# A change to a kernel

A Trainium2 kernel in raw Bass. Each change is traced through the code before it is run; then its result is given, and at the end why.

## The inputs

From the reference program:

~~~python
D_MODEL = 1024
BATCH = 1
SEQ = 256
DEPTH = 1
HEAD_DIM = 64
N_HEADS_MOBA = 8
N_HEADS_SB = 8
D_MOBA = N_HEADS_MOBA * HEAD_DIM
D_SB = N_HEADS_SB * HEAD_DIM
D_MIX = D_MOBA + D_SB
MOBA_BLOCK = 256
MOBA_TOPK = 3
MOBA_Q_CHUNK = 128
SB_Q_BLOCK = 128
REL_BUCKETS = 32
REL_MAX_DIST = 128
PEER_HEADS = 8
PEER_N_KEYS = 128
PEER_N_EXPERTS = PEER_N_KEYS * PEER_N_KEYS
PEER_D_KEY = 256
PEER_TOPK = 16
PEER_TOKEN_CHUNK = 128
PLE_DIM = 256
EPS = 1e-6
kernel_name = "hybrid_moba_stickbreak_peer_layer"
_drawn_inputs = setup_inputs
def setup_inputs(seed: int = 0) -> dict:
    key = jax.random.key(seed)
    ks = jax.random.split(key, 20)
    f = jnp.float32
    nrm = lambda k, shape, s: jax.random.normal(k, shape, f) * s
    gain = lambda k, shape: 1.0 + 0.05 * jax.random.normal(k, shape, f)
    return {
        "x": nrm(ks[0], (BATCH, SEQ, D_MODEL), 1.0),
        "p": nrm(ks[1], (DEPTH, BATCH, SEQ, PLE_DIM), 1.0),
        "rel_bias": nrm(ks[2], (REL_BUCKETS, N_HEADS_MOBA), 0.5),
        "attn_norm": gain(ks[3], (DEPTH, D_MODEL)),
        "w_in": nrm(ks[4], (DEPTH, D_MODEL, 3 * D_MIX), D_MODEL ** -0.5),
        "q_norm": gain(ks[5], (DEPTH, HEAD_DIM)),
        "k_norm": gain(ks[6], (DEPTH, HEAD_DIM)),
        "out_norm_moba": gain(ks[7], (DEPTH, D_MOBA)),
        "out_norm_sb": gain(ks[8], (DEPTH, D_SB)),
        "w_out": nrm(ks[9], (DEPTH, D_MIX, D_MODEL), D_MIX ** -0.5),
        "ffn_norm": gain(ks[10], (DEPTH, D_MODEL)),
        "peer_query": nrm(ks[11], (DEPTH, D_MODEL, PEER_HEADS, PEER_D_KEY), D_MODEL ** -0.5),
        "peer_sub_keys": nrm(ks[12], (DEPTH, 2, PEER_N_KEYS, PEER_D_KEY // 2), (PEER_D_KEY // 2) ** -0.5),
        "peer_u": nrm(ks[13], (DEPTH, PEER_N_EXPERTS, D_MODEL), D_MODEL ** -0.5),
        "peer_v": nrm(ks[14], (DEPTH, PEER_N_EXPERTS, D_MODEL), PEER_HEADS ** -0.5),
        "ple_norm": gain(ks[15], (DEPTH, D_MODEL)),
        "w_ple_gate": nrm(ks[16], (DEPTH, D_MODEL, D_MODEL), D_MODEL ** -0.5),
        "w_ple": nrm(ks[17], (DEPTH, PLE_DIM, D_MODEL), PLE_DIM ** -0.5),
    }
def setup_inputs(seed=0):
    import zlib
    import numpy as np
    out = dict(_drawn_inputs(seed))
    spreads = {}
    factors = {'ple_norm': 8.0}
    for name, (base, spread) in spreads.items():
        noise = np.random.default_rng([zlib.crc32(name.encode()), seed]).standard_normal(out[name].shape)
        drawn = base * np.exp(spread * noise) if base else spread * noise
        out[name] = __import__('jax').numpy.asarray(drawn.astype(out[name].dtype))
    for name, factor in factors.items():
        out[name] = (out[name] * factor).astype(out[name].dtype)
    return out
~~~

## The kernel

This version passes the check below. Parts that the changes do not touch are left out, as marked.

~~~python
from contextlib import ExitStack
import numpy as np
import concourse.bass as bass
from concourse import mybir
P = 128
SEQ = 256
D = 1024
DC = D // P
TT = SEQ // P
HD = 64
NH = 8
REL = 32
N_KEYS = 128
TOPK = 16
PH = 8
# ... lines 16 to 19 left out
GW = 512
RING = 4
LEAD = 2
FIRST = 64
# ... lines 24 to 26 left out
EXP_AT = 52
PICKS_AT = 56
# ... lines 29 to 37 left out
OUT0, QUERY0, N_GROUPS = 6, 8, 12
def layer_program(nc, x, p_t, rel_bias, bucket_onehot, consts, gains, qk_gain, w_in, w_out, w_query,
                  subkeys_t, u_chunks, v_chunks, w_gate, w_ple, out):
    f32, f32r, u32 = mybir.dt.float32, mybir.dt.float32r, mybir.dt.uint32
    ALU, ACT, AX = mybir.AluOpType, mybir.ActivationFunctionType, mybir.AxisListType
    ctx = ExitStack()
    with ctx:
# ... lines 45 to 50 left out
        ZONE = at
        BIG = ZONE + 4 * 13312
        assert BIG + 4 * P * SEQ <= nc.sbuf_usable_end
        def tile(name, shape, offset, dt=f32):
            return nc.alloc_sbuf_tensor_at(name, shape, dt, offset=offset)
        h = tile("h", [P, TT, D], where["h"])
        xt_hi = tile("xt_hi", [P, DC, SEQ], where["xt_hi"], f32r)
        xt_lo = tile("xt_lo", [P, DC, SEQ], where["xt_lo"], f32r)
        cst = tile("cst", [P, 5, P], where["cst"])
        gain = tile("gain", [P, 4, DC], where["gains"])
# ... lines 61 to 64 left out
        w_raw = tile("w_raw", [P, 2, DC, GW], BIG)
        w_hi = tile("w_hi", [P, 2, DC, GW], BIG + 4 * 8192, f32r)
        w_lo = tile("w_lo", [P, 2, DC, GW], BIG + 4 * 16384, f32r)
# ... lines 68 to 75 left out
        slots = tile("slots", [P, N_KEYS, SEQ], BIG)
# ... lines 77 to 100 left out
        s0 = tile("s0", [P, NH, P], ZONE)
        s1 = tile("s1", [P, NH, SEQ], ZONE + 4 * 1024)
# ... lines 103 to 115 left out
        late = tile("late", [P, RING, SEQ], ZONE + 4 * 6144)
        g_hi = tile("g_hi", [P, 2, SEQ], ZONE + 4 * 6144, f32r)
        g_lo = tile("g_lo", [P, 2, SEQ], ZONE + 4 * 6656, f32r)
        t_hi = tile("t_hi", [P, RING, D], ZONE + 4 * 7168, f32r)
        o = ZONE + 4 * 11264
        pick_t = tile("pick_t", [P, 3, SEQ], o); o += 4 * 768
        sk = tile("sk", [P, 2, N_KEYS], o); o += 4 * 256
        pick = tile("pick", [P, TT, 2, P], o); o += 4 * 512
        gate = tile("gate", [P, TT, PH, TOPK], o); o += 4 * 256
        assert o <= BIG
        bank = [ctx.enter_context(nc.psum_tensor(f"bank{b}", [P, 512], f32)) for b in range(8)]
        table = nc.dram_tensor("bias_table", (NH, TAB), f32, kind="Internal")
        def xt_half(k, c):
            return half(c // 2 + (4 if k == 2 else 0), c % 2)
        def end_t(tt, c):
            return bank[2 * tt + c // 4][:, P * (c % 4):P * (c % 4 + 1)]
        def out_bank(g, part, tt):
            return [4, 6, 0, 2][2 * g + part] + tt
        def half(b, j):
            return bank[b][:, 256 * j:256 * (j + 1)]
        def sem(name):
            return ctx.enter_context(nc.semaphore(name))
        small_loaded, tab_loaded = sem("small_loaded"), sem("tab_loaded")
        x_loaded = [sem(f"x_loaded{tt}") for tt in range(TT)]
        tab_made, tab_copied = sem("tab_made"), sem("tab_copied")
        tab_stored, bias_loaded = sem("tab_stored"), sem("bias_loaded")
# ... lines 142 to 149 stand in the diff
        squares_done, mean_ready, root_ready = sem("squares_done"), sem("mean_ready"), sem("root_ready")
        xs_ready, xt_done, xt_hi_ready, xt_lo_ready = (sem("xs_ready"), sem("xt_done"), sem("xt_hi_ready"),
                                                       sem("xt_lo_ready"))
# ... lines 153 to 157 left out
        qk_done, qk_biased, s_shifted, s_exp = sem("qk_done"), sem("qk_biased"), sem("s_shifted"), sem("s_exp")
# ... lines 159 to 166 left out
        hid_done, gelu_done = sem("hid_done"), sem("gelu_done")
        hit_ready, hit_used = sem("hit_ready"), sem("hit_used")
        hit_eq = sem("hit_eq")
        gate_shifted, gate_exp, picks_ready = sem("gate_shifted"), sem("gate_exp"), sem("picks_ready")
        pick_t_done, pick_t_out = sem("pick_t_done"), sem("pick_t_out")
# ... lines 172 to 181 left out
        end_t_done, end_hi_ready, end_lo_ready, end_rstd_ready = (sem("end_t_done"), sem("end_hi_ready"),
                                                                  sem("end_lo_ready"), sem("end_rstd_ready"))
# ... lines 184 to 187 left out
        v_lo = N_KEYS // RING + 1 - LEAD
        def used(n):
            if n < OUT0:
# ... lines 191 to 199 stand in the diff
            return w_out[n - OUT0] if n < QUERY0 else w_query[n - QUERY0]
        QSS, QRSTD = stats[:, 8:40], stats[:, 40:72]
        MX0, MX1, SUM = stats[:, 72:80], stats[:, 80:88], stats[:, 88:104]
# ... lines 203 to 206 left out
        def _(sp):
            for tt in range(TT):
                sp.dma_start(h[:, tt, :], x[tt * P:(tt + 1) * P, :]).then_inc(x_loaded[tt], 16)
# ... lines 210 to 224 stand in the diff
            sp.wait_ge(tab_stored, 16)
            sp.dma_start(skew[:, :, :], bass.AP(table, 0, [[1, P], [TAB, NH], [1, SEQ]])).then_inc(bias_loaded, 16)
            for n in range(3, N_GROUPS):
                load_group(n)
                if n == 9:
                    sp.wait_ge(spv_out, 2)
                    sp.wait_ge(pv_out, 2)
                    sp.dma_start(sk[:, :, :], subkeys_t).then_inc(sk_loaded, 16)
                    for q in range(RING):
                        sp.dma_start(t_raw[:, q, :], u_chunks[q]).then_inc(t_loaded[q], 16)
            def load_chunk(table, q, n):
                sp.dma_start(t_raw[:, q, :], table[bass.ds(n, 1)].rearrange("o p f -> (o p) f")
                             ).then_inc(t_loaded[q], 16)
            with sp.Fori(1, N_KEYS // RING) as i:
                for q in range(RING):
                    sp.wait_ge(hid_done, RING * i + q - RING + 1)
                    load_chunk(u_chunks, q, RING * i + q)
            for q in range(RING):
                sp.wait_ge(hid_done, N_KEYS - RING + q + 1)
                load_chunk(v_chunks, q, q)
            def v_loads(first, last, gate_weights):
                with sp.Fori(first, last) as i:
                    if gate_weights:
                        sp.dma_start(wg_raw[:, bass.ds(i - first, 1), :].rearrange("p o n -> p (o n)"),
                                     w_gate[:, bass.ds(i - first, 1), :].rearrange("p o n -> p (o n)")
                                     ).then_inc(wg_loaded, 16)
                    for q in range(RING):
                        sp.wait_ge(v_used, RING * i + q - RING + 1)
                        load_chunk(v_chunks, q, RING * i + q)
            v_loads(1, 12, False)
            sp.wait_ge(g_lo_ready, 32)
            v_loads(12, 20, True)
            v_loads(20, 22, False)
            sp.wait_ge(g_lo_ready, 82)
            sp.dma_start(wp_raw[:, :, :], w_ple).then_inc(wp_loaded, 16)
            sp.dma_start(pt_raw[:, :, :], p_t).then_inc(wp_loaded, 16)
            v_loads(22, N_KEYS // RING, False)
            for u, (tt, d0, width, b) in enumerate(END_PARTS):
                sp.wait_ge(y_ready, u + 1)
                sp.dma_start(out[tt * P:(tt + 1) * P, d0:d0 + width], h[:, tt, d0:d0 + width]).then_inc(stored, 16)
            sp.wait_ge(stored, 16 * len(END_PARTS))
        @block.scalar
        def _(act):
            steps = [0]
            def link(ins):
                steps[0] += 1
# ... lines 271 to 277 stand in the diff
            def squares(k, c, tt, src, dump):
                ss = list(norm_stats(k))[0]
                nc.scalar.activation(dump, src, ACT.Square, accum_out=ss[:, c:c + 1]).then_inc(squares_done, 1)
# ... lines 281 to 283 left out
            def transposed_hi(k, b, nth):
                act.wait_ge(xt_done, 4 * k + nth + 1)
                for c in (2 * b, 2 * b + 1):
                    ins = nc.scalar.activation(xt_hi[:, c, :], xt_half(k, c), ACT.Copy, scale=gain[:, k, c:c + 1])
                ins.then_inc(xt_hi_ready, 1)
            def out_of_psum(n):
                act.wait_ge(*used(n))
                b = 4 if n in (Q_M, Q_S) else 6
                for q in range(2):
                    if n in (Q_M, K_M):
                        dst = qk_nat[:, q, NH * n:NH * (n + 1), :].rearrange("p a b -> p (a b)")
# ... lines 295 to 298 left out
            nc.scalar.preload_act_table(ACT.Sqrt)
            for tt in range(TT):
                act.wait_ge(x_loaded[tt], 16)
                squares(0, tt, tt, h[:, tt, :], xs[:, tt, :])
# ... lines 303 to 314 stand in the diff
            split_group(2)
            out_of_psum(K_M)
            for b in range(4):
# ... lines 318 to 320 left out
            split_group(3)
# ... lines 322 to 324 left out
            for b in range(4):
                act.wait_ge(qkt_done, b + 1)
                nc.scalar.activation(qkt_m[:, 2 * b:2 * b + 2, :].rearrange("p a b -> p (a b)"), bank[b][:, :],
                                     ACT.Copy, scale=qkg[:, b // 2:b // 2 + 1]).then_inc(qkt_out, 1)
            split_group(4)
            out_of_psum(K_S)
            split_group(5)
            for e in range(2):
# ... lines 333 to 337 left out
                link(ins)
            nc.scalar.activation(sb_sp[:, 0, :], sb_sp[:, 0, :], ACT.Exp, scale=-1.0)
            link(nc.scalar.activation(sb_sp[:, 1, :], sb_sp[:, 1, :], ACT.Exp, scale=-1.0))
            for e in range(2):
                nc.scalar.activation(sb_sp[:, e, :], sb_sp[:, e, :], ACT.Ln, bias=1.0).then_inc(z_softplus, 1)
            nc.scalar.preload_act_table(ACT.Exp)
            split_group(6)
            split_group(7)
            for e in range(2):
                act.wait_ge(cum_done, e + 1)
                for b in range(3):
                    nc.scalar.activation(sb_w[:, e, 512 * b:512 * (b + 1)], bank[3 * e + b][:, :], ACT.Exp,
# ... lines 350 to 357 stand in the diff
                        act.wait_ge(spv_done, tt + 1)
                        nc.scalar.copy(o_nat[:, tt, 512:1024], bank[6 + tt][:, :]).then_inc(spv_out, 1)
                act.wait_ge(pt_done, b + 1)
# ... lines 361 to 363 left out
            nc.scalar.preload_act_table(ACT.Sqrt)
# ... lines 365 to 374 left out
            act.wait_ge(w_loaded[0], 16 * 4)
            act.wait_ge(*used(OUT0))
            for k in range(2):
                nc.scalar.activation(w_hi[:, 0, 4 * k:4 * k + 4, :], w_raw[:, 0, 4 * k:4 * k + 4, :],
                                     ACT.Copy).then_inc(w8_hi_ready, 1)
# ... lines 380 to 390 left out
            split_group(9)
            def query_part(n):
                act.wait_ge(*used(QUERY0 + n))
# ... lines 394 to 398 left out
            split_group(10)
            query_part(1)
            split_group(11)
            query_part(2)
            def table_hi(q, count):
                act.wait_ge(t_loaded[q % RING], 16 * count)
                nc.scalar.activation(t_hi[:, q % RING, :], t_raw[:, q % RING, :], ACT.Copy).then_inc(t_hi_ready, 1)
            query_part(3)
            for n in range(LEAD):
                table_hi(n, 1)
# ... lines 409 to 413 left out
            def u_steps(first, last):
                with act.Fori(first // RING, last // RING) as i:
                    for q in range(RING):
                        table_hi(q + LEAD, i + 1 + (q + LEAD) // RING)
                        act.wait_ge(hid_done, RING * i + q + 1)
# ... lines 419 to 438 stand in the diff
                nc.scalar.activation(late[:, q, :], bank[4 + q][:, 0:SEQ], ACT.Gelu).then_inc(gelu_done, 1)
            for q in range(RING):
                late_step(q, FIRST // RING, True)
            with act.Fori(FIRST // RING + 1, N_KEYS // RING) as i:
                for q in range(RING):
                    late_step(q, i)
            def gated_hi_of(tt, semaphore):
                t = slice(P * tt, P * (tt + 1))
                nc.scalar.activation(g_hi[:, 0, t], slots[:, 0, t], ACT.Copy).then_inc(semaphore, 1)
            def gated_hi(k, n):
                src = slots[:, bass.ds(n, 1), :].rearrange("p o t -> p (o t)")
                nc.scalar.activation(g_hi[:, k, :], src, ACT.Copy).then_inc(g_hi_ready, 1)
# ... lines 451 to 454 left out
            act.wait_ge(late_used, N_KEYS - FIRST)
            def v_step(q, i, skip=(), first=False):
# ... lines 457 to 460 left out
                if q + LEAD not in skip:
                    table_hi(q + LEAD, i + 1 + (q + LEAD) // RING + N_KEYS // RING)
            def gate_weights_hi(c):
                act.wait_ge(wg_loaded, 16 * DC)
                at = bass.ds(c, 1)
                nc.scalar.activation(wg_hi[:, at, :], wg_raw[:, at, :], ACT.Copy).then_inc(wg_hi_ready, 1)
# ... lines 467 to 475 left out
            for k in range(2):
                nc.scalar.activation(wp_hi[:, k, :], wp_raw[:, k, :], ACT.Copy).then_inc(ple_hi, 1)
                v_steps(23 + k, 24 + k)
            nc.scalar.activation(pt_hi[:, :, :], pt_raw[:, :, :], ACT.Copy).then_inc(ple_hi, 1)
# ... lines 480 to 482 left out
                gate_weights_hi(i - 25)
            for q in range(RING):
                v_step(q, N_KEYS // RING - 1, skip=(RING, RING + 1))
# ... lines 486 to 496 stand in the diff
            root(3, 0, 2)
            nc.scalar.preload_act_table(ACT.Sigmoid)
            act.wait_ge(end_rstd_ready, 1)
# ... lines 500 to 504 left out
        def _(dve):
            steps = [0]
            def link(ins):
                steps[0] += 1
                ins.then_inc(dve_step, 1)
                dve.wait_ge(dve_step, steps[0])
            def split_group(n):
                dve.wait_ge(w_hi_ready, split_count(n))
                nc.vector.tensor_tensor(w_lo[:, n % 2, :, :], w_raw[:, n % 2, :, :],
                                        w_hi[:, n % 2, :, :].bitcast(f32), ALU.subtract).then_inc(w_lo_ready, 1)
            def mean(k, count, first, last, n):
                ss, ms, _ = norm_stats(k)
                dve.wait_ge(squares_done, count)
                nc.vector.tensor_scalar(ms[:, first:last], ss[:, first:last], 1.0 / n, EPS, ALU.mult,
# ... lines 519 to 522 left out
                return nc.vector.reciprocal(rstd[:, first:last], rstd[:, first:last])
            def scaled(k, tt):
                nc.vector.tensor_scalar(xs[:, tt, :], h[:, tt, :], list(norm_stats(k))[2][:, tt:tt + 1], None,
                                        ALU.mult).then_inc(xs_ready, 1)
# ... lines 527 to 549 stand in the diff
                link(nc.vector.tensor_tensor(square[:, :, :], qk_nat[:, tt, :, :], qk_nat[:, tt, :, :], ALU.mult))
                link(nc.vector.tensor_reduce(QSS[:, 16 * tt:16 * tt + 16], square[:, :, :], AX.X, ALU.add))
            nc.vector.tensor_scalar(QSS, QSS, 1.0 / HD, EPS, ALU.mult, ALU.add).then_inc(qk_mean, 1)
            dve.wait_ge(qk_root, 1)
            link(nc.vector.reciprocal(QRSTD, QRSTD))
            for tt in range(TT):
                r = QRSTD[:, 16 * tt:16 * tt + 16].unsqueeze(2).to_broadcast([P, 2 * NH, HD])
                nc.vector.tensor_tensor(qk_nat[:, tt, :, :], qk_nat[:, tt, :, :], r, ALU.mult).then_inc(qk_normed, 1)
            split_group(3)
            split_group(4)
            split_group(5)
# ... lines 561 to 572 left out
            split_group(6)
            value_out(1, 1)
            dve.wait_ge(bias_ready, 4)
            def biased(r, dst, first, n, s_from):
                dve.wait_ge(qk_done, r + 1)
                for e in range(2):
                    a, b = first + e, first + e + 2 * n - 1
                    ins = nc.vector.scalar_tensor_tensor(
# ... lines 581 to 599 stand in the diff
            for tt in range(TT):
                dve.wait_ge(pv_done, tt + 1)
                r = SUM[:, 8 * tt:8 * tt + 8].unsqueeze(2).to_broadcast([P, NH, HD])
                nc.vector.tensor_tensor(o_nat[:, tt, 0:512].rearrange("p (a b) -> p a b", a=NH),
                                        bank[tt][:, :].rearrange("p (a b) -> p a b", a=NH), r,
                                        ALU.mult).then_inc(pv_out, 1)
# ... lines 606 to 608 left out
            link(inverse(1, 3, 0, 4))
            r_out = list(norm_stats(1))[2]
            def projected(g, tt, first_part=None):
                for part in range(2):
                    if first_part:
                        dve.wait_ge(out_done, first_part + part)
                    cols = slice(512 * g, 512 * g + 512)
                    ins = nc.vector.scalar_tensor_tensor(out=h[:, tt, cols], in0=bank[out_bank(g, part, tt)][:, :],
                                                         scalar=r_out[:, 2 * part + tt:2 * part + tt + 1],
                                                         in1=h[:, tt, cols], op0=ALU.mult, op1=ALU.add)
                    if part == 0:
                        link(ins)
                ins.then_inc(h1_ready, 1)
            dve.wait_ge(*used(OUT0))
            for tt in range(TT):
                projected(0, tt)
            def split_query0(k):
                dve.wait_ge(w8_hi_ready, k + 1)
                c = slice(4 * k, 4 * k + 4)
                nc.vector.tensor_tensor(w_lo[:, 0, c, :], w_raw[:, 0, c, :], w_hi[:, 0, c, :].bitcast(f32),
                                        ALU.subtract).then_inc(w8_lo_ready, 1)
# ... lines 630 to 645 left out
            def table_lo(q, count):
                dve.wait_ge(t_hi_ready, count)
                nc.vector.tensor_tensor(t_lo[:, q % RING, :], t_raw[:, q % RING, :],
                                        t_hi[:, q % RING, :].bitcast(f32), ALU.subtract).then_inc(t_lo_ready, 1)
# ... lines 650 to 688 left out
            def positions(tt):
# ... lines 690 to 705 left out
                nc.vector.tensor_tensor(gate[:, tt, :, :], best_v[:, tt, :, :], top,
                                        ALU.subtract).then_inc(gate_shifted, 1)
# ... lines 708 to 721 left out
            def gates_of_picks():
                dve.wait_ge(gate_exp, 1)
# ... lines 724 to 726 left out
                nc.vector.tensor_tensor(gate[:, :, :, :], gate[:, :, :, :],
                                        GSUM.rearrange("p (a b) -> p a b", a=TT).unsqueeze(3).to_broadcast(
                                            [P, TT, PH, TOPK]), ALU.mult).then_inc(picks_ready, 1)
# ... lines 730 to 751 left out
            for q in range(3):
                dve.wait_ge(pick_t_done, q + 1)
                nc.vector.tensor_copy(pick_t[:, q, :], half(q, 0)).then_inc(pick_t_out, 1)
            table_lo(0, FIRST + 1)
            def one_hots(k, s):
                for q in range(4):
                    t = 4 * s + q
                    ins = nc.vector.tensor_scalar(hot_j[:, k, q, :], iota, pick_t[:, 1, bass.ds(t, 1)],
                                                  pick_t[:, 2, bass.ds(t, 1)], ALU.is_equal, ALU.mult)
                ins.then_inc(hot_j_ready, 1)
            def gated_set(b, s):
                dve.wait_ge(gates_done, s + 1)
                dst = slots[:, :, bass.ds(4 * s, 4)]
                nc.vector.tensor_tensor(dst, dst, bank[b][:, :].rearrange("p (t j) -> p j t", t=4),
                                        ALU.mult).then_inc(gated, 1)
            def late_gelu(q, n, count):
                dve.wait_ge(gelu_done, n + 1)
                dve.wait_ge(gated, count)
                dst = slots[:, bass.ds(n, 1), :].rearrange("p o t -> p (o t)")
                nc.vector.tensor_tensor(dst, dst, late[:, q, :], ALU.mult).then_inc(late_used, 1)
            def late_step(q, i, nth=2):
# ... lines 773 to 775 left out
                if nth == 1:
                    dve.wait_ge(ones_ready, (N_KEYS - FIRST) // ONES)
                    dve.wait_ge(gelu_done, FIRST)
# ... lines 779 to 785 left out
            def gated_lo_of(tt, semaphore):
                t = slice(P * tt, P * (tt + 1))
                nc.vector.tensor_tensor(g_lo[:, 0, t], slots[:, 0, t], g_hi[:, 0, t].bitcast(f32),
                                        ALU.subtract).then_inc(semaphore, 1)
            dve.wait_ge(pick_t_out, 3)
# ... lines 791 to 795 left out
            dve.wait_ge(late_used, N_KEYS - FIRST - 1)
# ... lines 797 to 802 left out
            def gated_lo(k, n):
                dve.wait_ge(g_hi_ready, n + 1)
                src = slots[:, bass.ds(n, 1), :].rearrange("p o t -> p (o t)")
                nc.vector.tensor_tensor(g_lo[:, k, :], src, g_hi[:, k, :].bitcast(f32),
                                        ALU.subtract).then_inc(g_lo_ready, 1)
            def v_step(q, i, skip=()):
                if q + 1 not in skip:
                    gated_lo((q + 1) % 2, RING * i + q + 1)
                if q + LEAD not in skip:
                    table_lo(q + LEAD, N_KEYS + RING * i + q + LEAD + 1)
            def gate_weights_lo(c):
                dve.wait_ge(wg_hi_ready, c + 1)
                at = bass.ds(c, 1)
                nc.vector.tensor_tensor(wg_lo[:, at, :], wg_raw[:, at, :], wg_hi[:, at, :].bitcast(f32),
                                        ALU.subtract).then_inc(wg_lo_ready, 1)
# ... lines 818 to 824 left out
            for q in range(RING):
                v_step(q, N_KEYS // RING - 1, skip=(RING, RING + 1))
                if q >= 2:
                    gate_weights_lo(DC - 4 + q)
            for tt in range(TT):
                if tt:
                    dve.wait_ge(v_used, N_KEYS)
                else:
                    dve.wait_ge(v_tile0_done, 1)
                for q in range(2):
# ... lines 835 to 849 stand in the diff
                d = slice(d0, d0 + width)
                dve.wait_ge(sig_ready, u + 1)
                link(nc.vector.tensor_tensor(sig[:, tt, d], sig[:, tt, d],
                                             bank[4 + 2 * tt + d0 // 512][:, d0 % 512:d0 % 512 + width], ALU.mult))
                nc.vector.tensor_tensor(h[:, tt, d], h[:, tt, d], sig[:, tt, d], ALU.add).then_inc(y_ready, 1)
        @block.gpsimd
        def _(pool):
# ... lines 857 to 871 left out
            def table_lo(q, n):
                pool.wait_ge(t_hi_ready, n + 1)
                nc.gpsimd.tensor_tensor(t_lo[:, q, :], t_raw[:, q, :], t_hi[:, q, :].bitcast(f32),
                                        ALU.subtract).then_inc(t_lo_pool, 1)
            def u_steps(first, last):
                with pool.Fori(first // RING, last // RING) as i:
                    for q in range(RING):
                        if (q + LEAD) % RING:
                            table_lo((q + LEAD) % RING, RING * i + q + LEAD)
            def ones_steps(first, last):
                for n in range(first, last):
                    if (n + LEAD) % RING:
                        table_lo((n + LEAD) % RING, n + LEAD)
                    at = FIRST + ONES * (n - ONES_AT)
                    nc.gpsimd.memset(slots[:, at:at + ONES, :], 1.0).then_inc(ones_ready, 1)
            for n in range(1, LEAD):
                table_lo(n, n)
            u_steps(0, ONES_AT)
            pool.wait_ge(halves_done, 1)
            ones_steps(ONES_AT, TOPK_END)
            pool.wait_ge(hit_used, 4)
# ... lines 893 to 912 stand in the diff
                for q in range(RING):
                    late_step(q, i)
            pool.wait_ge(ple_hi, 3)
            nc.gpsimd.tensor_tensor(wp_lo[:, :, :], wp_raw[:, :, :], wp_hi[:, :, :].bitcast(f32),
                                    ALU.subtract).then_inc(ple_lo, 1)
            nc.gpsimd.tensor_tensor(pt_lo[:, :, :], pt_raw[:, :, :], pt_hi[:, :, :].bitcast(f32),
                                    ALU.subtract).then_inc(ple_lo, 1)
        @block.tensor
        def _(pe):
# ... lines 922 to 924 left out
            def transposes(k, count):
                for tt in range(TT):
                    pe.wait_ge(xs_ready, count + tt + 1)
                    for c in range(DC):
                        ins = transpose(xs, tt, c, xt_half(k, c)[:, P * tt:P * (tt + 1)])
# ... lines 930 to 938 left out
            def rows_group(n, b, tile_done=None, read=None):
                pe.wait_ge(*split(n))
                for tt in range(TT):
# ... lines 942 to 944 left out
                    ins = three(bank[b + tt][:, :], [((xt_hi[:, c, t], xt_lo[:, c, t]),
                                                      (w_hi[:, n % 2, c, :], w_lo[:, n % 2, c, :])) for c in range(DC)])
# ... lines 947 to 949 left out
            def columns_group(n, b):
                pe.wait_ge(*split(n))
                for q in range(4):
# ... lines 953 to 960 stand in the diff
                ins.then_inc(w_used, 1)
# ... lines 962 to 970 stand in the diff
                    mm(dst, xt_hi[:, c, t], w_lo[:, 0, c, :], start=False, stop=False)
                    ins = mm(dst, xt_lo[:, c, t], w_hi[:, 0, c, :], start=False, stop=(c == DC - 1))
            ins.then_inc(w_used, 1)
            pe.wait_ge(tab_loaded, 32)
            pe.wait_ge(table_row, 1)
            mm(bank[7][0:NH, 0:TAB], tab_in[:, TAB:TAB + NH], tab_in[:, 0:TAB], start=True, stop=True).then_inc(
# ... lines 977 to 1010 left out
            def softmax_scores(r, tt, first, n, b):
                width = P * (tt + 1)
                for i in range(n):
                    for e in range(2):
                        hh = first + 2 * i + e
# ... lines 1016 to 1036 left out
            pe.wait_ge(qk_biased, 1)
            softmax_scores(2, 1, 4, 2, 6)
            pe.wait_ge(qk_biased, 2)
            pe.wait_ge(s_exp, 1)
            for hh in range(NH):
                ins = nc.tensor.transpose(bank[hh // 4][:, P * (hh % 4):P * (hh % 4 + 1)], s0[:, hh, :], ident)
                if hh % 4 == 3:
                    ins.then_inc(pt_done, 1)
            pe.wait_ge(qk_biased, 3)
            pe.wait_ge(w_masked, 2)
            for tt in range(TT):
                for hh in range(NH):
                    e, i = hh % 2, hh // 2
                    cols = slice(512 + HD * hh, 512 + HD * (hh + 1))
                    dst = bank[6 + tt][:, HD * hh:HD * (hh + 1)]
# ... lines 1052 to 1055 left out
                                 stop=True)
                ins.then_inc(spv_done, 1)
            pe.wait_ge(pt_out, 2)
            for hh in range(NH):
# ... lines 1060 to 1068 stand in the diff
                if hh % 2:
                    ins.then_inc(pt_done, 1)
            for hh in range(NH):
                if hh % 2 == 0:
                    pe.wait_ge(pt_out, 3 + hh // 2)
                place = (2 + hh // 2) % 4
                for ss in range(2):
                    c = 256 * (hh % 2) + P * ss
                    ins = mm(bank[1][:, HD * hh:HD * (hh + 1)], probs_t[:, place, c:c + P],
                             v_all[:, ss, HD * hh:HD * (hh + 1)], start=(ss == 0), stop=(ss == 1))
            ins.then_inc(pv_done, 1)
            for part, out_ready in ((1, spv_out), (0, pv_out)):
                pe.wait_ge(out_ready, 2)
                for c in range(4 * part, 4 * part + 4):
                    for tt in range(TT):
                        ins = transpose(o_nat, tt, c, xt_half(1, c)[:, P * tt:P * (tt + 1)])
# ... lines 1085 to 1091 stand in the diff
                       for c in range(4 * part, 4 * part + 4)]).then_inc(out_done, 1)
            pe.wait_ge(w_lo_ready, OUT0)
            for part in (1, 0):
                for tt in range(TT):
                    projection(0, part, tt)
            pe.wait_ge(w_lo_ready, OUT0 + 1)
            for tt in range(TT):
                for part in range(2):
                    projection(1, part, tt)
            pe.wait_ge(h1_ready, 2)
            transposes(2, TT)
            for n in range(4):
# ... lines 1104 to 1107 left out
                columns_group(QUERY0 + n, 2 * (n % 2))
# ... lines 1109 to 1119 left out
            def hidden(q):
                three(bank[4 + q][:, 0:SEQ], [((t_hi[:, q, P * c:P * (c + 1)], t_lo[:, q, P * c:P * (c + 1)]),
                                               (xt_hi[:, c, :], xt_lo[:, c, :])) for c in range(DC)]
                      ).then_inc(hid_done, 1)
# ... lines 1124 to 1127 left out
            def u_steps(first, last):
                with pe.Fori(first // RING, last // RING) as i:
                    for q in range(RING):
                        pe.wait_ge(*u_lo(q, i))
                        pe.wait_ge(gelu_done, RING * i + q - RING + 1)
                        hidden(q)
# ... lines 1134 to 1152 left out
            def late_step(q, i, first=False):
# ... lines 1154 to 1156 left out
                pe.wait_ge(gelu_done, n - RING + 1)
# ... lines 1158 to 1202 left out
                three(bank[4 + u][:, :], [((pt_hi[:, c, t], pt_lo[:, c, t]), (wp_hi[:, c, d], wp_lo[:, c, d]))
                                          for c in range(PLE // P)]).then_inc(ple_done, 1)
            for tt in range(TT):
# ... lines 1206 to 1212 stand in the diff
                dst = bank[b][:, 0:width]
                if u == 4:
                    pe.wait_ge(sig_ready, 1)
                for c in range(DC):
                    if c % 4 == 0:
                        pe.wait_ge(end_lo_ready, 2 * tt + c // 4 + 1)
                        if c == 0 and b % 2:
                            pe.wait_ge(end_lo_ready, 2 * tt + 2)
                    mm(dst, xt_hi[:, c, t], wg_hi[:, c, d], start=(c == 0), stop=False, skip_group_check=True)
                    mm(dst, xt_hi[:, c, t], wg_lo[:, c, d], start=False, stop=False, skip_group_check=True)
                    ins = mm(dst, xt_lo[:, c, t], wg_hi[:, c, d], start=False, stop=(c == DC - 1),
# ... lines 1224 to 1239 left out
def by_group(w, width=GW):
    k, n = w.shape
    return np.ascontiguousarray(w.reshape(k // P, P, n // width, width).transpose(2, 1, 0, 3))
def kernel(**inputs):
# ... lines 1244 to 1246 left out
    w_in = by_group(a["w_in"][0])[[0, 1, 3, 4, 2, 5]]
# ... lines 1248 to 1274 left out
~~~

## The check

Each version is built for the chip and then run in the instruction-level simulator with its race detector on. The run must end, and the outputs must be finite and agree with the reference within bounds. A version can fail by a data race, a semaphore race, a deadlock, NaN or inf, wrong values, a read of memory that it has not written, or a refusal by the build. The simulator fills memory that was never written with NaN and refuses most reads of bytes that still belong to an earlier tile. The race detector takes semaphore waits and drains, with what follows from them, as order. Queue order serves between TensorE's matmuls and transposes, except in the row-tile case below; on another engine it does not order a compute instruction's write after an earlier compute instruction's read, whatever the distance. It also counts as data races, when nothing orders them, two engines on one PSUM bank and 32-partition quadrant, reads included; two matmuls from different row tiles of one tiling mode into one bank and quadrant; and two Pool instructions in which different Q7 cores both read or both write the same 16 partitions, the cores being counted from each operand's start partition. A wait on an engine's compute instruction covers its earlier compute instructions. Most reads of SBUF or PSUM bytes last written under another tensor's name are refused, padding included.

## Change 1, to the kernel above

~~~diff
--- before.py
+++ after.py
@@ -142,8 +142,8 @@
         flip_done, bias_ready = sem("flip_done"), sem("bias_ready")
         w_loaded = [sem("w_loaded0"), sem("w_loaded1")]
         w_hi_ready, w_lo_ready, w_used = sem("w_hi_ready"), sem("w_lo_ready"), sem("w_used")
-        w0_loaded = [sem(f"w0_loaded{b}") for b in range(4)]
-        w0_hi_ready, w0_lo_ready = sem("w0_hi_ready"), sem("w0_lo_ready")
+        quarter_loaded = [sem(f"quarter_loaded{b}") for b in range(8)]
+        quarter_hi, quarter_lo = sem("quarter_hi"), sem("quarter_lo")
         w8_hi_ready, w8_lo_ready = sem("w8_hi_ready"), sem("w8_lo_ready")
         v_tile_done, v_out = sem("v_tile_done"), sem("v_out")
         out_done = sem("out_done")
@@ -191,9 +191,9 @@
                 return w_used, n + 1
             return (out_done, 4 * (n - OUT0 + 1)) if n < QUERY0 else (w_used, n + 1 - (QUERY0 - OUT0))
         def split_count(n):
-            return n - (n > QUERY0)
+            return n - 1 - (n > QUERY0)
         def split(n):
-            return {0: (w0_lo_ready, 4), QUERY0: (w8_lo_ready, 2)}.get(n, (w_lo_ready, split_count(n)))
+            return {0: (quarter_lo, 4), 1: (quarter_lo, 8), QUERY0: (w8_lo_ready, 2)}.get(n, (w_lo_ready, split_count(n)))
         def w_source(n):
             if n < OUT0:
                 return w_in[n]
@@ -210,15 +210,16 @@
             sp.dma_start(cst[:, :, :], consts).then_inc(small_loaded, 16)
             sp.dma_start(gain[:, :, :], gains).then_inc(small_loaded, 16)
             sp.dma_start(qkg[:, :], qk_gain).then_inc(small_loaded, 16)
-            for b in range(4):
-                sp.dma_start(w_raw[:, 0, 2 * b:2 * b + 2, :], w_in[0, :, 2 * b:2 * b + 2, :]).then_inc(w0_loaded[b], 16)
+            for n in range(2):
+                for b in range(4):
+                    sp.dma_start(w_raw[:, n, 2 * b:2 * b + 2, :], w_in[n, :, 2 * b:2 * b + 2, :]
+                                 ).then_inc(quarter_loaded[4 * n + b], 16)
             sp.dma_start(tab_in[:, 0:TAB], bucket_onehot).then_inc(tab_loaded, 16)
             sp.dma_start(tab_in[0:REL, TAB:TAB + NH], rel_bias).then_inc(tab_loaded, 16)
             def load_group(n):
                 if n >= 2:
                     sp.wait_ge(*split(n - 2))
                 sp.dma_start(w_raw[:, n % 2, :, :], w_source(n)).then_inc(w_loaded[n % 2], 16)
-            load_group(1)
             load_group(2)
             sp.wait_ge(tab_copied, 1)
             sp.dma_start(table.ap(), tab_out[:, :]).then_inc(tab_stored, 16)
@@ -271,7 +272,7 @@
                 ins.then_inc(act_step, 1)
                 act.wait_ge(act_step, steps[0])
             def split_group(n):
-                act.wait_ge(w_loaded[n % 2], 16 * ((n + 1) // 2))
+                act.wait_ge(w_loaded[n % 2], 16 * (n // 2))
                 if n >= 2:
                     act.wait_ge(*used(n - 2))
                 nc.scalar.activation(w_hi[:, n % 2, :, :], w_raw[:, n % 2, :, :], ACT.Copy).then_inc(w_hi_ready, 1)
@@ -303,12 +304,13 @@
                 act.wait_ge(mean_ready, tt + 1)
                 root(0, tt, tt + 1)
             act.wait_ge(small_loaded, 48)
-            for b in range(4):
-                act.wait_ge(w0_loaded[b], 16)
-                nc.scalar.activation(w_hi[:, 0, 2 * b:2 * b + 2, :], w_raw[:, 0, 2 * b:2 * b + 2, :],
-                                     ACT.Copy).then_inc(w0_hi_ready, 1)
-                transposed_hi(0, b, b)
-            split_group(1)
+            for n in range(2):
+                for b in range(4):
+                    act.wait_ge(quarter_loaded[4 * n + b], 16)
+                    nc.scalar.activation(w_hi[:, n, 2 * b:2 * b + 2, :], w_raw[:, n, 2 * b:2 * b + 2, :],
+                                         ACT.Copy).then_inc(quarter_hi, 1)
+                    if n == 0:
+                        transposed_hi(0, b, b)
             act.wait_ge(tab_made, 1)
             nc.scalar.copy(tab_out[:, :], bank[7][0:NH, 0:TAB]).then_inc(tab_copied, 1)
             out_of_psum(Q_M)
@@ -350,8 +352,9 @@
                                          scale=SCALE).then_inc(w_exp, 1)
             act.wait_ge(s_shifted, 1)
             nc.scalar.activation(s0[:, :, :], s0[:, :, :], ACT.Exp).then_inc(s_exp, 1)
-            act.wait_ge(s_shifted, 2)
-            nc.scalar.activation(s1[:, :, :], s1[:, :, :], ACT.Exp).then_inc(s_exp, 1)
+            for k in range(2):
+                act.wait_ge(s_shifted, 2 + k)
+                nc.scalar.activation(s1[:, 4 * k:4 * k + 4, :], s1[:, 4 * k:4 * k + 4, :], ACT.Exp).then_inc(s_exp, 1)
             for b in range(6):
                 if b == 2:
                     for tt in range(TT):
@@ -419,20 +422,32 @@
                         nc.scalar.activation(slots[:, bass.ds(RING * i + q, 1), :].rearrange("p o t -> p (o t)"),
                                              bank[4 + q][:, 0:SEQ], ACT.Gelu).then_inc(gelu_done, 1)
             nc.scalar.preload_act_table(ACT.Gelu)
+            def u_gelu(q, i):
+                act.wait_ge(hid_done, RING * i + q + 1)
+                nc.scalar.activation(slots[:, bass.ds(RING * i + q, 1), :].rearrange("p o t -> p (o t)"),
+                                     bank[4 + q][:, 0:SEQ], ACT.Gelu).then_inc(gelu_done, 1)
             u_steps(0, EXP_AT)
-            act.wait_ge(gate_shifted, TT)
-            nc.scalar.activation(gate[:, :, :, :], gate[:, :, :, :], ACT.Exp).then_inc(gate_exp, 1)
-            nc.scalar.preload_act_table(ACT.Gelu)
-            u_steps(EXP_AT, FIRST)
+            for q in range(RING):
+                table_hi(q + LEAD, EXP_AT // RING + 1 + (q + LEAD) // RING)
+                if q == 0:
+                    act.wait_ge(gate_shifted, TT)
+                    nc.scalar.activation(gate[:, :, :, :], gate[:, :, :, :], ACT.Exp).then_inc(gate_exp, 1)
+                    nc.scalar.preload_act_table(ACT.Gelu)
+                u_gelu(q, EXP_AT // RING)
+            u_steps(EXP_AT + RING, PICKS_AT + RING)
             def one_hots(k, count):
                 act.wait_ge(hot_i_diff, count)
                 nc.scalar.activation(hot_i[:, k, :, :], hot_i[:, k, :, :], ACT.Square).then_inc(hot_i_square, 1)
                 act.wait_ge(hot_i_square, count)
                 nc.scalar.activation(hot_i[:, k, :, :], hot_i[:, k, :, :], ACT.Relu, scale=-1.0,
                                      bias=1.0).then_inc(hot_i_ready, 1)
+            for k in range(2):
+                one_hots(k, k + 1)
+            u_steps(PICKS_AT + RING, FIRST)
             def late_step(q, i, first=False):
                 table_hi(q + LEAD, i + 1 + (q + LEAD) // RING)
-                one_hots(q % 2, RING * i + q - FIRST + 1)
+                if not (first and q < 2):
+                    one_hots(q % 2, RING * i + q - FIRST + 1)
                 if not first:
                     act.wait_ge(late_used, RING * i + q - FIRST - RING + 1)
                 act.wait_ge(hid_done, RING * i + q + 1)
@@ -486,11 +501,13 @@
                 if q >= 2:
                     gate_weights_hi(DC - 4 + q)
             for tt in range(TT):
-                act.wait_ge(end_t_done, tt + 1)
                 for c in range(DC):
+                    if c % 4 == 0:
+                        act.wait_ge(end_t_done, 2 * tt + c // 4 + 1)
                     ins = nc.scalar.activation(xt_hi[:, c, P * tt:P * (tt + 1)], end_t(tt, c), ACT.Copy,
                                                scale=gain[:, 3, c:c + 1])
-                ins.then_inc(end_hi_ready, 1)
+                    if c % 4 == 3:
+                        ins.then_inc(end_hi_ready, 1)
             for tt in range(TT):
                 squares(3, tt, tt, h[:, tt, :], xs_end[:, tt, :])
             act.wait_ge(mean_ready, 6)
@@ -527,23 +544,22 @@
             def transposed_lo(k, b, nth):
                 dve.wait_ge(xt_hi_ready, 4 * k + nth + 1)
                 for c in (2 * b, 2 * b + 1):
-                    ins = nc.vector.scalar_tensor_tensor(out=xt_lo[:, c, :], in0=xt_half(k, c),
-                                                         scalar=gain[:, k, c:c + 1],
-                                                         in1=xt_hi[:, c, :].bitcast(f32), op0=ALU.mult,
-                                                         op1=ALU.subtract)
-                ins.then_inc(xt_lo_ready, 1)
+                    nc.vector.scalar_tensor_tensor(out=xt_lo[:, c, :], in0=xt_half(k, c), scalar=gain[:, k, c:c + 1],
+                                                   in1=xt_hi[:, c, :].bitcast(f32), op0=ALU.mult,
+                                                   op1=ALU.subtract).then_inc(xt_lo_ready, 1)
             nc.vector.memset(tab_in[REL:REL + 1, TAB:TAB + NH], -1e30).then_inc(table_row, 1)
             for tt in range(TT):
                 mean(0, tt + 1, tt, tt + 1, D)
                 link(inverse(0, tt + 1, tt, tt + 1))
                 scaled(0, tt)
-            for b in range(4):
-                dve.wait_ge(w0_hi_ready, b + 1)
-                nc.vector.tensor_tensor(w_lo[:, 0, 2 * b:2 * b + 2, :], w_raw[:, 0, 2 * b:2 * b + 2, :],
-                                        w_hi[:, 0, 2 * b:2 * b + 2, :].bitcast(f32),
-                                        ALU.subtract).then_inc(w0_lo_ready, 1)
-                transposed_lo(0, b, b)
-            split_group(1)
+            for n in range(2):
+                for b in range(4):
+                    dve.wait_ge(quarter_hi, 4 * n + b + 1)
+                    nc.vector.tensor_tensor(w_lo[:, n, 2 * b:2 * b + 2, :], w_raw[:, n, 2 * b:2 * b + 2, :],
+                                            w_hi[:, n, 2 * b:2 * b + 2, :].bitcast(f32),
+                                            ALU.subtract).then_inc(quarter_lo, 1)
+                    if n == 0:
+                        transposed_lo(0, b, b)
             split_group(2)
             dve.wait_ge(group_out, 4)
             for tt in range(TT):
@@ -581,19 +597,19 @@
                         out=dst[:, a:b:2, :], in0=bank[[6, 0, 6][r] + e][:, :].rearrange("p (a b) -> p a b", a=n), scalar=SCALE,
                         in1=bias[:, a:b:2, s_from:SEQ], op0=ALU.mult, op1=ALU.add)
                 ins.then_inc(qk_biased, 1)
-            def shifted(tt, s, mx):
-                dve.wait_ge(qk_biased, [1, 3][tt])
-                link(nc.vector.tensor_reduce(mx, s[:, :, :], AX.X, ALU.max))
-                n = [P, SEQ][tt]
-                nc.vector.tensor_tensor(s[:, :, :], s[:, :, :], mx.unsqueeze(2).to_broadcast([P, NH, n]),
+            def shifted(r, s, mx, n):
+                dve.wait_ge(qk_biased, r + 1)
+                link(nc.vector.tensor_reduce(mx, s, AX.X, ALU.max))
+                nc.vector.tensor_tensor(s, s, mx.unsqueeze(2).to_broadcast([P, mx.shape[1], n]),
                                         ALU.subtract).then_inc(s_shifted, 1)
             biased(0, s0, 0, 4, P)
-            shifted(0, s0, MX0)
+            shifted(0, s0[:, :, :], MX0, P)
             biased(1, s1, 0, 2, 0)
             biased(2, s1, 4, 2, 0)
-            shifted(1, s1, MX1)
+            shifted(1, s1[:, 0:4, :], MX1[:, 0:4], SEQ)
+            shifted(2, s1[:, 4:8, :], MX1[:, 4:8], SEQ)
             for tt, s in ((0, s0), (1, s1)):
-                dve.wait_ge(s_exp, tt + 1)
+                dve.wait_ge(s_exp, [1, 3][tt])
                 link(nc.vector.tensor_reduce(SUM[:, 8 * tt:8 * tt + 8], s[:, :, :], AX.X, ALU.add))
                 link(nc.vector.reciprocal(SUM[:, 8 * tt:8 * tt + 8], SUM[:, 8 * tt:8 * tt + 8]))
             split_group(7)
@@ -835,15 +851,15 @@
                     nc.vector.tensor_tensor(h[:, tt, 512 * q:512 * q + 512], h[:, tt, 512 * q:512 * q + 512],
                                             bank[2 * tt + q][:, :], ALU.add).then_inc(h2_ready, 1)
             for tt in range(TT):
-                dve.wait_ge(end_hi_ready, tt + 1)
                 for c in range(DC):
+                    if c % 4 == 0:
+                        dve.wait_ge(end_hi_ready, 2 * tt + c // 4 + 1)
                     t = slice(P * tt, P * (tt + 1))
-                    if c == 4:
-                        ins.then_inc(end_lo_ready, 1)
                     ins = nc.vector.scalar_tensor_tensor(out=xt_lo[:, c, t], in0=end_t(tt, c), scalar=gain[:, 3, c:c + 1],
                                                          in1=xt_hi[:, c, t].bitcast(f32), op0=ALU.mult,
                                                          op1=ALU.subtract)
-                ins.then_inc(end_lo_ready, 1)
+                    if c % 4 == 3:
+                        ins.then_inc(end_lo_ready, 1)
             mean(3, 12, 0, 2, D)
             inverse(3, 6, 0, 2).then_inc(end_rstd_ready, 1)
             for u, (tt, d0, width, b) in enumerate(END_PARTS):
@@ -893,20 +909,22 @@
             pool.wait_ge(gate_shifted, TT)
             ones_end = ONES_AT + (N_KEYS - FIRST) // ONES
             ones_steps(TOPK_END, ones_end)
-            u_steps(ones_end, FIRST)
             def one_hots(k, s):
                 chosen = pick_t[:, 0, bass.ds(4 * s, 4)].unsqueeze(2).to_broadcast([P, 4, P])
                 nc.gpsimd.tensor_tensor(hot_i[:, k, :, :], iota.unsqueeze(1).to_broadcast([P, 4, P]), chosen,
                                         ALU.subtract).then_inc(hot_i_diff, 1)
+            pool.wait_ge(pick_t_out, 3)
+            for k in range(2):
+                one_hots(k, k)
+            u_steps(ones_end, FIRST)
             def late_step(q, i, first=False):
                 n = RING * i + q
                 s = n - FIRST
                 if not (first and q < 2):
                     pool.wait_ge(gates_done, s - 1)
-                one_hots(q % 2, s)
+                    one_hots(q % 2, s)
                 if (q + LEAD) % RING:
                     table_lo((q + LEAD) % RING, n + LEAD)
-            pool.wait_ge(pick_t_out, 3)
             for q in range(RING):
                 late_step(q, FIRST // RING, True)
             with pool.Fori(FIRST // RING + 1, N_KEYS // RING) as i:
@@ -953,8 +971,8 @@
                     m = slice(P * q, P * (q + 1))
                     dst = half(b + q // 2, q % 2)
                     for c in range(DC):
-                        if n == QUERY0 and q == 0 and c % 2 == 0:
-                            pe.wait_ge(xt_lo_ready, 8 + c // 2 + 1)
+                        if n == QUERY0 and q == 0:
+                            pe.wait_ge(xt_lo_ready, 2 * DC + c + 1)
                         mm(dst, w_hi[:, n % 2, c, m], xt_hi[:, c, :], start=(c == 0), stop=False)
                         mm(dst, w_lo[:, n % 2, c, m], xt_hi[:, c, :], start=False, stop=False)
                         ins = mm(dst, w_hi[:, n % 2, c, m], xt_lo[:, c, :], start=False, stop=(c == DC - 1))
@@ -962,9 +980,8 @@
             pe.wait_ge(small_loaded, 48)
             transposes(0, 0)
             for c in range(DC):
-                if c % 2 == 0:
-                    pe.wait_ge(xt_lo_ready, c // 2 + 1)
-                    pe.wait_ge(w0_lo_ready, c // 2 + 1)
+                pe.wait_ge(xt_lo_ready, c + 1)
+                pe.wait_ge(quarter_lo, c // 2 + 1)
                 for tt in range(TT):
                     t, dst = slice(P * tt, P * (tt + 1)), bank[4 + tt][:, :]
                     mm(dst, xt_hi[:, c, t], w_hi[:, 0, c, :], start=(c == 0), stop=False)
@@ -1060,9 +1077,10 @@
                 ins = mm(bank[0][:, HD * hh:HD * (hh + 1)], probs_t[:, hh // 4, P * (hh % 4):P * (hh % 4 + 1)],
                          v_all[:, 0, HD * hh:HD * (hh + 1)], start=True, stop=True)
             ins.then_inc(pv_done, 1)
-            pe.wait_ge(s_exp, 2)
             pe.wait_ge(w_exp, 6)
             for hh in range(NH):
+                if hh % 4 == 0:
+                    pe.wait_ge(s_exp, 2 + hh // 4)
                 for ss in range(2):
                     c = 256 * (hh % 2) + P * ss
                     ins = nc.tensor.transpose(bank[2 + hh // 2][:, c:c + P], s1[:, hh, P * ss:P * (ss + 1)], ident)
@@ -1085,7 +1103,7 @@
                     if c % 2:
                         ins.then_inc(xt_done, 1)
             def projection(g, part, tt):
-                pe.wait_ge(xt_lo_ready, 4 + (2 if part else 4))
+                pe.wait_ge(xt_lo_ready, DC + (4 if part else 8))
                 t, k = slice(P * tt, P * (tt + 1)), (OUT0 + g) % 2
                 three(bank[out_bank(g, part, tt)][:, :],
                       [((xt_hi[:, c, t], xt_lo[:, c, t]), (w_hi[:, k, c, :], w_lo[:, k, c, :]))
@@ -1206,7 +1224,8 @@
                 pe.wait_ge(h2_ready, 2 * (tt + 1))
                 for c in range(DC):
                     ins = transpose(h, tt, c, end_t(tt, c))
-                ins.then_inc(end_t_done, 1)
+                    if c % 4 == 3:
+                        ins.then_inc(end_t_done, 1)
             pe.wait_ge(wg_lo_ready, DC)
             for u, (tt, d0, width, b) in enumerate(END_PARTS):
                 t, d = slice(P * tt, P * (tt + 1)), slice(d0, d0 + width)
~~~

### Trace

1. Hunks in order.
 - Semaphores: `w0_loaded` (4) becomes `quarter_loaded` (8); `w0_hi_ready`/`w0_lo_ready` become `quarter_hi`/`quarter_lo`.
 - `split_count(n)` drops by one; `split(1)` becomes `(quarter_lo, 8)`.
 - SP: groups 0 and 1 load in quarters into `w_raw[:, 0]` and `w_raw[:, 1]`; `load_group(1)` is removed.
 - ACT `split_group` waits `16 * (n // 2)` on `w_loaded`; quarters of both groups go to `w_hi`; `split_group(1)` is removed.
 - ACT exp of `s1` in two head halves, `s_exp` reaching 3.
 - ACT u loop rearranged around `gate_exp`, first two `one_hots` moved earlier.
 - ACT, DVE, PE end part: `end_t_done`, `end_hi_ready` counted per four chunks.
 - DVE `xt_lo_ready` counted per chunk; quarters of `w_lo`; `split_group(1)` removed.
 - DVE `shifted` by score round, `s_exp` waits [1, 3].
 - Pool `one_hots` 0 and 1 moved earlier.
 - PE: waits on `xt_lo_ready`, `quarter_lo`, `s_exp`, and `projection` rescaled.

2. Quarter loads. SP increments `quarter_loaded[4 * n + b]` once each by 16; ACT waits 16 on each. First trip n=0, b=0: chunks 0-1 of slot 0. Last n=1, b=3: index 7, chunks 6-7 of slot 1. Each semaphore has one DMA, as the Trainium skill's DMA page asks (one semaphore per in-flight transfer). DVE waits `quarter_hi` at `4 * n + b + 1`, 1 to 8. These agree.

3. `w_loaded` counts. Slot 0 now receives groups 2, 4, 6, 8, 10; slot 1 receives 3, 5, 7, 9, 11. `16 * (n // 2)` gives 16 for n=2 and 3, 48 for n=7, 64 for n=9, 80 for n=10 and 11. The unchanged `act.wait_ge(w_loaded[0], 16 * 4)` for group 8: slot 0's fourth load is group 8, so it still fits. Overwrite of slot 0 by `load_group(2)` waits `split(0)` = `(quarter_lo, 4)`, and `load_group(3)` waits `split(1)` = `(quarter_lo, 8)`: both raw readers are done, since DVE's subtract follows ACT's copy.

4. `w_hi_ready` and `w_lo_ready` counts. Groups split by `split_group`: 2, 3, 4, 5, 6, 7, 9, 10, 11 (0 and 1 in quarters, 8 through `w8_hi_ready`/`w8_lo_ready`). So increments are: group 2 gives 1, group 6 gives 5, group 7 gives 6, group 9 gives 7. `split_count`: 2 gives 1, 6 gives 5, 7 gives 6, 9 gives 9-1-1 = 7, 11 gives 9. Everything that goes through `split()` or `split_count()` agrees.

5. Does anything use `w_lo_ready` with a literal count? Yes, on PE, in lines no hunk touches:
 `pe.wait_ge(w_lo_ready, OUT0)` before `projection(0, part, tt)`, and `pe.wait_ge(w_lo_ready, OUT0 + 1)` before `projection(1, part, tt)`.
 With `OUT0` = 6 they want 6 and 7. Before the change groups 1 to 6 gave 6 and group 7 gave 7, exactly the projection weights. Now 6 is group 7 and 7 is group 9.

6. First wait, 6: does group 7 get split without the projections? `load_group(7)` waits `split(5)` = 4. ACT `split_group(7)` waits `used(5)` = `(w_used, 6)`, an earlier PE product. DVE `split_group(7)` follows the `SUM` loop, which needs `s_exp` 3. None needs `out_done`. This wait is only later than necessary; PE then issues four projections of g=0, and `out_done` reaches 4.

7. Second wait, 7: who supplies the seventh increment? Only DVE's `split_group(9)`, which waits `w_hi_ready` at `split_count(9)` = 7. That is ACT's `split_group(9)`, which first runs `act.wait_ge(*used(n - 2))`, with `used(7)` = `(out_done, 4 * (7 - 6 + 1))` = `(out_done, 8)`. `out_done` goes from 4 to 8 only through `projection(1, ...)`, whose `three(...)` ends with `.then_inc(out_done, 1)`. Those four are behind PE's wait for 7. The cycle is PE wait `w_lo_ready` 7, DVE group 9, ACT `out_done` 8, PE.

8. Could a left-out line add a seventh increment? The old counts were exact with groups 1 to 7 giving 7: an extra increment would have broken `split(n)` for the later groups, and the diff adds none. Could group 8 add one? `split_query0` increments `w8_lo_ready`, and `split_count` subtracts it for n > 8. So no other source exists.

9. Anything that fails before this point? `s1` halves: `biased(1)` fills heads 0-3 (rows 0,2 and 1,3), `biased(2)` heads 4-7. `shifted(1)` waits `qk_biased` 2, links its max into `MX1[:, 0:4]`, then subtracts; `shifted(2)` waits 3 and uses `MX1[:, 4:8]`. ACT waits `s_shifted` 2 then 3 and exponentiates disjoint halves. The sum of `s1` waits `s_exp` 3.

10. PE transposes of `s1`: hh=0 waits `s_exp` 2, hh=4 waits 3; each reads its own head. Destination banks 2 to 5 were read by the `w_exp` activations, closed by `pe.wait_ge(w_exp, 6)`, kept in front of the loop.

11. `xt_lo_ready` per chunk: pass 0 gives 1 to 8, PE waits `c + 1`, so c=7 waits 8. Pass 1 gives 9 to 16: part 1 (first, four chunks) waits 12 and part 0 waits 16. Pass 2 waits `2 * DC + c + 1`, 17 to 24. The increments come from one in-order DVE stream, and a wait covers earlier ones. `quarter_lo` at `c // 2 + 1` also fits.

12. Places after the hang, briefly. ACT steps 52-55 by hand, `u_steps(56, 60)`, `one_hots` 0 and 1, `u_steps(60, 64)`: all 64 steps are present. In the end part, `end_t_done` reaches 4; ACT and DVE wait 2*tt + c//4 + 1; bank `2 * tt + c // 4` is wholly written before its first reader, and PE then works in a different bank. `ONES_AT` and `TOPK_END` stand in left-out lines, so Pool's new order cannot be traced to the end, but it comes after the projections.

13. Weighing. The stale literal `OUT0 + 1` closes a cycle that does not depend on timing: six increments of `w_lo_ready` are available and PE asks for seven, with the seventh behind PE itself. No earlier race or unwritten read was found in the printed lines. The forecast is a deadlock at the second output projection.

Verdict before the run: it deadlocks (chance of passing: 3 in 100).

### Result

The version deadlocked.

~~~text
DeadlockException: Deadlock detected!
simulate(): machine quiescent with 19 timeline(s) still parked — deadlock:
  core 0 I-1300: parked on SemWait { wait: SyncWait { sync_type: semaphore, id: 129, ant_name: Some("out_done"), wait_mode: sem_ge_imm, wait_value: Some(5), wait_reg: None }, receive_overhead_ns: 7 }
  core 0 I-158: parked on SemWait { wait: SyncWait { sync_type: semaphore, id: 126, ant_name: Some("w8_lo_ready"), wait_mode: sem_ge_imm, wait_value: Some(2), wait_reg: None }, receive_overhead_ns: 0 }
  core 0 I-2473: parked on SemWait { wait: SyncWait { sync_type: semaphore, id: 170, ant_name: Some("t_hi_ready"), wait_mode: sem_ge_imm, wait_value: Some(2), wait_reg: None }, receive_overhead_ns: 35 }
  core 0 I-3293: parked on SemWait { wait: SyncWait { sync_type: semaphore, id: 113, ant_name: Some("w_lo_ready"), wait_mode: sem_ge_imm, wait_value: Some(7), wait_reg: None }, receive_overhead_ns: 12 }
  core 0 I-592: parked on SemWait { wait: SyncWait { sync_type: semaphore, id: 161, ant_name: Some("h1_ready"), wait_mode: sem_ge_imm, wait_value: Some(3), wait_reg: None }, receive_overhead_ns: 8 }
[cut]
~~~

## Trying a fix

Steps 5 and 7 found it: the `w_lo_ready` line parked at 7 is PE's untouched literal `OUT0 + 1`, and `out_done` parked at 5 needs the projection behind it. Both literals must follow the lowered `split_count`; `split(OUT0)` and `split(OUT0 + 1)` supply 5 and 6.

~~~diff
--- before.py
+++ after.py
@@ -1109,9 +1109,9 @@
                       [((xt_hi[:, c, t], xt_lo[:, c, t]), (w_hi[:, k, c, :], w_lo[:, k, c, :]))
                        for c in range(4 * part, 4 * part + 4)]).then_inc(out_done, 1)
-            pe.wait_ge(w_lo_ready, OUT0)
+            pe.wait_ge(*split(OUT0))
             for part in (1, 0):
                 for tt in range(TT):
                     projection(0, part, tt)
-            pe.wait_ge(w_lo_ready, OUT0 + 1)
+            pe.wait_ge(*split(OUT0 + 1))
             for tt in range(TT):
                 for part in range(2):
~~~

The waits become 5 and 6, reached by groups 6 and 7, whose splits need no projection, so `out_done` can pass 4. Each wait still covers its own group's `w_lo`, and through it `w_hi`. The other printed counts agree. What remains is a second fault behind the deadlock: the earlier one-hots on Pool and ACT, whose bounds `ONES_AT` and PE partner lines are left out. A pass is the more likely outcome. Chance of passing: 87 in 100.

The patched version passed the check.

The pass confirms that the projections get past both waits and that the earlier one-hots hold in the simulator; the patched version was not run on a chip. The patch cures the fault and gives up no part of the change. "Both literals must follow" is too strong: the first, `OUT0`, asked for 6, which group 7 gave, so it was merely late. The two edits were not tested apart.

## Why change 1 failed

The deciding rule is the code's own arithmetic: a wait cannot be met when the increment it needs lies behind it. Before the change both literals were right, because group 1 also counted on `w_lo_ready`. A chip would hang too: the Trainium skill's page on debugging hangs lists unsatisfiable semaphore waits among the causes of a hang (not run).

The trace in hindsight. Steps 4, 5 and 7 decided it. Step 7 is loose in "which first runs `act.wait_ge(*used(n - 2))`": the first wait in `split_group` is on `w_loaded[n % 2]`. Its ring through ACT's `out_done` 8 is a real dependency, but the message shows a shorter one: `out_done` 5 is parked, likely on DVE in `projected`, and `h1_ready` 3, likely on ACT, both likely before group 9. DVE's call of `split_group(9)` stands in left-out lines, so step 7 inferred it. Step 8 inferred that no other increment exists; the parked wait at 7 settles that none came in time. Step 12 left Pool's constants open; the patched version keeps Pool's new order, so that order holds, in the simulator only.

To carry over. When a change moves groups off a counting semaphore and rescales the helper that computes its counts, search every wait on that semaphore for literal counts that bypass the helper, and check whether each one's last increment lies behind the wait itself.
